# A change to a kernel

A Trainium2 kernel in Tile. Each change is traced through the code before it is run; then its result is given, and at the end why.

## The inputs

From the reference program:

~~~python
D_MODEL = 1024
BATCH = 1
SEQ = 256
DEPTH = 1
GRID_W = 64
CTX_LEN = 256
HEAD_DIM = 64
ATT_HEADS = 8
ATT_KV_HEADS = 2
ATT_GROUPS = ATT_HEADS // ATT_KV_HEADS
ATT_DIM = ATT_HEADS * HEAD_DIM
KV_DIM = ATT_KV_HEADS * HEAD_DIM
WINDOW = 128
BLOCK = 128
ROPE_BASE = 10000.0
ATT_SCALE = HEAD_DIM ** -0.5
NEG_INF = -1e30
RWKV_HEADS = 8
RWKV_DIM = RWKV_HEADS * HEAD_DIM
DECAY_LORA = 64
ICL_LORA = 64
GATE_LORA = 128
GN_EPS = 64e-5
N_EXPERTS = 32
TOP_K = 4
D_EXPERT = D_MODEL
SWIGLU_LIMIT = 7.0
SWIGLU_ALPHA = 1.702
MOE_BLOCK = 128
RMS_EPS = 1e-6
ATT_COLS = ATT_DIM + 2 * KV_DIM
RWKV_SIZES = (RWKV_DIM, RWKV_DIM, RWKV_DIM, DECAY_LORA, DECAY_LORA, ICL_LORA, ICL_LORA, GATE_LORA)
RWKV_COLS = sum(RWKV_SIZES)
RWKV_OFFSETS = tuple(int(o) for o in np.cumsum(RWKV_SIZES)[:-1])
GATE_COLS = 2 * D_MODEL
PROJ_COLS = ATT_COLS + RWKV_COLS + GATE_COLS
F32 = jnp.float32
kernel_name = 'hybrid_gqa_rwkv7_moe_diffusion_layer'
~~~

## The kernel

This version passes the check below. Parts that the changes do not touch are left out, as marked.

~~~python
import math
from contextlib import ExitStack
import concourse.bass as bass
import concourse.tile as tile
from concourse import mybir
from concourse._compat import with_exitstack
F32 = mybir.dt.float32
I32 = mybir.dt.int32
AF = mybir.ActivationFunctionType
ALU = mybir.AluOpType
PSUM = bass.MemoryType.PSUM
AX = mybir.AxisListType
D = 1024
T = 256
NE = 32
HD = 64
ATT_SCALE = HD ** -0.5
GN_EPS = 64e-5
RMS_EPS = 1e-6
LIMIT = 7.0
ALPHA = 1.702
EH = math.exp(-0.5)
SLOT = 64
K0, WL, AL, R0, V0, GL, KA, VA, Q0, G0 = 0, 4, 5, 6, 10, 14, 15, 16, 17, 22
NT_IN = 38
_PC = {}
def _layout():
    o = 0
    for name, n in (("c", 16), ("bada", 16), ("gpre", 8), ("rb", 15), ("mup", 15), ("mun", 15),
                    ("qb", 4), ("kb", 1), ("w0", 8), ("a0", 8), ("kk", 4), ("ka", 4), ("rk", 4),
                    ("lnw", 4), ("lnb", 4), ("gb", 16)):
        _PC[name] = (o, n)
        o += n
    return o
NPC = _layout()
CO = {}
def _clayout():
    o = 0
    for name, n in (("bones", 128), ("cen", 128), ("rot", 128), ("cos", 256), ("sin", 256),
                    ("am0", 128), ("am1", 128), ("sm0", 128), ("sm1", 128), ("scan", 512)):
        CO[name] = (o, n)
        o += n
    o = 2048
    for name, n in (("ident", 128), ("tri", 128), ("one", 2)):
        CO[name] = (o, n)
        o += n
    return o
NCO = _clayout()
@with_exitstack
def kernel_body(ctx: ExitStack, tc: tile.TileContext, A, out, dbg=None, stop=None):
    nc = tc.nc
    PE, V, S, G = nc.tensor, nc.vector, nc.scalar, nc.gpsimd
    dma = nc.sync.dma_start
    def mm(o, lhsT, rhs, start=True, stop=True):
        PE.matmul(o, lhsT, rhs, start=start, stop=stop)
    def show(name, ap):
        if dbg is not None and name in dbg:
            dma(dbg[name], ap)
    psum = ctx.enter_context(tc.tile_pool(name="psum", bufs=1, space=PSUM))
    heap = ctx.enter_context(tc.tile_pool(name="heap", bufs=1))
    work = ctx.enter_context(tc.tile_pool(name="work", bufs=1))
    keep = ctx.enter_context(tc.tile_pool(name="keep", bufs=1))
    dram = ctx.enter_context(tc.tile_pool(name="dram", bufs=1, space=bass.MemoryType.DRAM))
    banks = {"pm": 3, "pf": 2, "pa": 3}
    works = {"wz": 4, "we": 5}
    def view(t, shape, p0=0):
        n = 1
        for d in shape[1:]:
            n *= d
        v = t[p0:p0 + shape[0], 0:n]
        if len(shape) == 3:
            v = v.rearrange("p (a b) -> p a b", b=shape[2])
        elif len(shape) == 4:
            v = v.rearrange("p (a b c) -> p a b c", b=shape[2], c=shape[3])
        return v
    def bank(tag, shape=(128, 512)):
        return view(psum.tile([128, 512], F32, tag=tag, name=tag, bufs=banks[tag]), shape)
    def U(slot, name, shape=(128, 2048)):
        return view(heap.tile([128, 2048], F32, tag="u" + slot, name=name), shape)
    def W(tag, name, shape):
        return view(work.tile([128, 520], F32, tag=tag, name=name, bufs=works[tag]), shape)
    def small(name, n, bufs=2):
        return work.tile([128, n], F32, tag=name, name=name, bufs=bufs)
    cst2 = keep.tile([128, NCO - 2048], F32, name="cst2")
    pc = keep.tile([128, NPC], F32, name="pc")
# ... lines 86 to 99 left out
    def C(name, a=0, b=None):
        o, n = CO[name]
        t = cst
        if o >= 2048:
            t, o = cst2, o - 2048
        return t[:, o + a:o + (n if b is None else b)]
    def P(name, i=0, n=None):
        o, m = _PC[name]
        return pc[:, o + i:o + i + (1 if n is None else n)]
    ident = C("ident")
    silu = keep.tile([128, 8, 2], F32, name="silu")
    cT = keep.tile([128, 8, 32], F32, name="cT")
    G.memset(cT, 0.0)
    cv = P("c", 0, 16).rearrange("p (k r) -> p k r", r=2)
    S.activation(silu, cv, AF.Tanh, scale=0.5)
    V.tensor_scalar(silu, silu, 1.0, 0.5, op0=ALU.add, op1=ALU.mult)
    V.tensor_tensor(cT[:, :, 0:2], silu, cv, op=ALU.mult)
    def rms_scale(src, slot):
        junk = U(slot, "junk", (128, D))
        ss = small("ss", 1, 4)
        S.activation(junk, src, AF.Square, accum_out=ss)
        V.tensor_scalar(ss, ss, 1.0 / D, RMS_EPS, op0=ALU.mult, op1=ALU.add)
        S.activation(ss, ss, AF.Sqrt)
        V.reciprocal(ss, ss)
        return ss
    def mean_scale(ss):
        V.tensor_tensor(ss[:, 0:1], ss[:, 0:1], ss[:, 1:2], op=ALU.add)
        V.tensor_scalar(ss[:, 0:1], ss[:, 0:1], 1.0 / D, RMS_EPS, op0=ALU.mult, op1=ALU.add)
        S.activation(ss[:, 0:1], ss[:, 0:1], AF.Sqrt)
        V.reciprocal(ss[:, 0:1], ss[:, 0:1])
    hTs = [U(f"h{i}", f"hT{i}", (128, 4, 512)) for i in range(2)]
    def hT(k):
        return hTs[k // 4][:, k % 4, :]
    for i in range(4):
        rs = rms_scale(xin[i], "a5")
        V.tensor_scalar(xin[i], xin[i], rs, None, op0=ALU.mult)
# ... lines 136 to 143 left out
    mod = keep.tile([128, 2, 2, 4, 2], F32, name="mod")
# ... lines 145 to 172 left out
    pairs = {}
    def load_in(ti):
        p = ti // 2
        if p not in pairs:
            n = len(pairs)
            pairs[p] = U(("w0", "w1", "t0")[n if n < 3 else (n - 3) % 2], "win", (128, 2, 1024))
            dma(pairs[p], A["win"][p].rearrange("p a k c -> p a (k c)"))
        return pairs[p][:, ti % 2].rearrange("p (k c) -> p k c", c=128)
    def proj(ti, n, tag="pf", ps=None, ks=range(8)):
        w = load_in(ti)
        if ps is None:
            ps = bank(tag, (128, n))
        for k in ks:
            mm(ps, w[:, k, :], hT(k)[:, 0:n], k == 0, k == 7)
        return ps
    for ti in range(0, 6, 2):
# ... lines 189 to 192 left out
    lora = U("a1", "lora", (128, 3, 512))
# ... lines 194 to 199 left out
    if stop == "hT":
        return
    for ti in range(6):
        proj(ti, 512, ps=first[ti], ks=range(4, 8))
    dpc = keep.tile([128, 64], F32, name="dpc")
    c0, bc0, hw0, ha0, hka, oka = (dpc[:, a:b] for a, b in ((0, 15), (15, 30), (30, 38), (38, 46), (46, 50), (50, 54)))
    nkkc, qb8 = dpc[:, 54:58], dpc[:, 58:62]
    V.tensor_tensor(c0, P("mup", 0, 15), P("mun", 0, 15), op=ALU.add)
    V.tensor_scalar(c0, c0, -1.0, 1.0, op0=ALU.mult, op1=ALU.add)
    V.tensor_tensor(bc0, P("rb", 0, 15), c0, op=ALU.mult)
    V.tensor_scalar(hw0, P("w0", 0, 8), 0.5, None, op0=ALU.mult)
    V.tensor_scalar(ha0, P("a0", 0, 8), 0.5, None, op0=ALU.mult)
    V.tensor_scalar(hka, P("ka", 0, 4), 0.5, None, op0=ALU.mult)
    V.tensor_scalar(oka, P("ka", 0, 4), -0.5, 1.0, op0=ALU.mult, op1=ALU.add)
    V.tensor_scalar(nkkc, P("kk", 0, 4), -1.0, None, op0=ALU.mult)
    V.tensor_scalar(qb8, P("qb", 0, 4), ATT_SCALE, None, op0=ALU.mult)
    hgb = keep.tile([128, 16], F32, name="hgb")
    V.tensor_scalar(hgb, P("gb", 0, 16), 0.5, None, op0=ALU.mult)
    sinks = keep.tile([128, 8], F32, name="sinks")
    dma(sinks, A["sinks"].partition_broadcast(128))
    bvr = keep.tile([128, 128], F32, name="bvr")
    dma(bvr, A["bv"].partition_broadcast(128))
    ones = keep.tile([128, 128], F32, name="ones")
    G.memset(ones, 1.0)
    def shifted(ti, n, dst):
        ps = first[ti] if ti < 6 else proj(ti, n)
        ns = n // 256
        zp = W("wz", "zp", (128, 2, 258))
        G.memset(zp[:, 0:ns, 0:258:257], 0.0)
        u = W("wz", "zu", (128, 512))
        psv = ps.rearrange("p (s t) -> p s t", t=256)
        uv = u[:, 0:n].rearrange("p (s t) -> p s t", t=256)
        S.activation(zp[:, 0:ns, 1:257], psv, AF.Identity, bias=P("rb", ti))
        S.activation(uv, psv, AF.Identity, bias=bc0[:, ti:ti + 1], scale=c0[:, ti:ti + 1])
        V.scalar_tensor_tensor(uv, zp[:, 0:ns, 0:256], P("mup", ti), uv, op0=ALU.mult, op1=ALU.add)
        V.scalar_tensor_tensor(dst.rearrange("p (s t) -> p s t", t=256), zp[:, 0:ns, 2:258], P("mun", ti), uv,
                               op0=ALU.mult, op1=ALU.add)
    kf, nkk = U("a3", "kf", (128, 4, 512)), U("a4", "nkk", (128, 4, 512))
    misc = U("a2", "thal", (128, 4, 512))
    th, al, gl = misc[:, 0], misc[:, 1], misc[:, 2, 0:256]
    rks = U("a5", "rks", (128, 2, 4, 256))
    rf, ksum = rks[:, 0], rks[:, 1]
    vf = U("a6", "vf", (128, 4, 512))
    for j in range(4):
        shifted(K0 + j, 512, kf[:, j])
    shifted(WL, 512, th)
    shifted(AL, 512, al)
    for j in range(4):
        sq = W("wz", "sq", (128, 512))
        S.activation(sq, kf[:, j], AF.Square, scale=P("kk", j))
        ps = bank("pm")
        mm(ps, C("bones"), sq)
        S.activation(nkk[:, j], ps, AF.Sqrt)
    S.activation(th, th, AF.Tanh)
    for j in range(4):
        V.tensor_scalar(nkk[:, j], nkk[:, j], 1e-12, None, op0=ALU.max)
        V.reciprocal(nkk[:, j], nkk[:, j])
        V.scalar_tensor_tensor(nkk[:, j], kf[:, j], nkkc[:, j:j + 1], nkk[:, j], op0=ALU.mult, op1=ALU.mult)
    dr_mod = dram.tile([4, 1024], F32, name="drmod")
    ada = {}
    def ada_tile(b, k, slot):
        if k == 0:
            ada[b] = U("q0", "acc")
        acc = ada[b]
        w = U(slot, "wb")
        dma(w, A["wada2"][b, k])
        if k == 0:
            V.tensor_scalar(acc, w, cT[:, k, 0:1], None, op0=ALU.mult)
        else:
            V.scalar_tensor_tensor(acc, w, cT[:, k, 0:1], acc, op0=ALU.mult, op1=ALU.add)
        if k < 7:
            return
        mbg = [W("wz", "mbg", (128, 512)) for _ in range(2)]
        for i in range(2):
            dma(mbg[i], A["mrow"][b, i])
        ps = bank("pa")
        for j in range(4):
            mm(ps[32 * j:32 * j + 32], ones[:, 0:32], acc[:, j * 512:(j + 1) * 512])
        V.tensor_tensor(mbg[0], ps, mbg[0], op=ALU.add)
        V.scalar_tensor_tensor(mbg[0], mbg[0], C("one", b, b + 1), mbg[1], op0=ALU.add, op1=ALU.mult)
        dma(dr_mod[2 * b:2 * b + 2].rearrange("a (h n) -> (a h) n", n=512), mbg[0][0:128:32])
    for k in range(8):
        ada_tile(0, k, ("b0", "b1", "j0", "j1", "x0", "s1")[k % 6])
    LCP = keep.tile([128, 4, 2, 8], F32, name="LCP")
    LCl = keep.tile([64, 2, 8, 8], F32, name="LCl")
    sc0 = [U(f"s{d}", f"sc0{d}", (128, 8, 4, 64)) for d in range(2)]
    bkt0 = [U(f"b{d}", f"bkt0{d}", (128, 8, 4, 64)) for d in range(2)]
    dr_ch = dram.tile([2, 4, 128, 4, 448], F32, name="drch")
    dr_m = [dram.tile([2, 64, 8, 4, 64], F32, name=f"dm{s}") for s in range(2)]
    nfeat = [0]
    def chunks(t):
        return t.rearrange("p (c t) -> p c t", t=64)
    def feat(j, d):
        dp = slice(d * 64, d * 64 + 64)
        o = 1 - d
        i = nfeat[0]
        nfeat[0] += 1
        fac = U(f"j{i % 2}", "fac")
        bk = [view(fac[:, q * 512:(q + 1) * 512], (128, 4, 128)) for q in range(2)]
        a0 = view(fac[:, 1024:1280], (128, 4, 64))
        ax = view(fac[:, 1280:1792], (128, 4, 128))
        ps = bank("pm")
        mm(ps, lora[dp, 0, j * 128:(j + 1) * 128], th[dp])
        tm = U("t0", "tm", (128, 4, 512))
        ld, cb, ti, kfac = (tm[:, q] for q in range(4))
        S.activation(ld, ps, AF.Tanh, scale=0.5, bias=hw0[:, d * 4 + j:d * 4 + j + 1])
        G.tensor_scalar(ld, ld, -0.5 * EH, -0.5 * EH, op0=ALU.mult, op1=ALU.add)
        if d == 0:
            V.tensor_tensor_scan(cb, C("scan"), ld, 0.0, ALU.mult, ALU.add)
        else:
            V.tensor_tensor_scan(cb[:, ::-1], C("scan"), ld[:, ::-1], 0.0, ALU.mult, ALU.add)
        Ee = W("we", "Ee", (128, 8, 65))
        Ei = W("we", "Ei", (128, 8, 64))
        G.memset(Ee[:, :, 64 * d:64 * d + 1], 1.0)
        S.activation(Ee[:, :, o:o + 64], chunks(cb), AF.Exp)
        S.activation(Ei, chunks(cb), AF.Exp, scale=-1.0)
        if d == 0:
            G.tensor_copy(LCP[:, j, 0, 1:8], Ee[:, 0:7, 64])
            G.tensor_copy(LCP[:, j, 0, 0:1], Ee[:, 7:8, 64])
        else:
            G.tensor_copy(LCP[:, j, 1, 0:7], Ee[:, 1:8, 0])
            G.tensor_copy(LCP[:, j, 1, 7:8], Ee[:, 7:8, 0])
        ps = bank("pm")
        mm(ps, lora[dp, 1, j * 128:(j + 1) * 128], al[dp])
        S.activation(ti, ps, AF.Tanh, scale=0.5, bias=ha0[:, d * 4 + j:d * 4 + j + 1])
        S.activation(kfac, ti, AF.Identity, scale=hka[:, j:j + 1], bias=oka[:, j:j + 1])
        G.tensor_tensor(kfac, kfac, kf[:, j], op=ALU.mult)
        if d == 0:
            G.tensor_copy(ksum[:, j], kfac[:, 0:256])
        else:
            G.tensor_tensor(ksum[:, j], ksum[:, j], kfac[:, 0:256], op=ALU.add)
        V.scalar_tensor_tensor(ti, ti, 1.0, nkk[:, j], op0=ALU.add, op1=ALU.mult)
        tiv, kv, nkv = chunks(ti), chunks(kfac), chunks(nkk[:, j])
        Ex = Ee[:, :, d:d + 64]
        for s in range(2):
            cs = slice(4 - 4 * s, 8 - 4 * s)
            V.scalar_tensor_tensor(bk[s][:, :, 0:64], tiv[:, cs], -0.5, Ei[:, cs], op0=ALU.mult, op1=ALU.mult)
            V.tensor_tensor(bk[s][:, :, 64:128], kv[:, cs], Ei[:, cs], op=ALU.mult)
            V.tensor_tensor(a0 if s == 0 else ax[:, :, 0:64], nkv[:, cs], Ex[:, cs], op=ALU.mult)
        V.tensor_tensor(ax[:, :, 64:128], chunks(rf[:, j]), Ee[:, 0:4, o:o + 64], op=ALU.mult)
        xt = U("x0", "xt", (128, 4, 448))
        for par in range(2):
            pr = slice(par * 64, par * 64 + 64)
            h = 2 * j + par
            ps = bank("pm", (128, 4, 64))
            for c in range(4):
                mm(ps[:, c, :], bk[0][pr, c, :], a0[pr, c, :])
            V.tensor_tensor(sc0[d][:, h], ps, C(f"sm{d}", 0, 64).unsqueeze(1).to_broadcast([128, 4, 64]), op=ALU.mult)
            ps = bank("pm", (128, 4, 128))
            for c in range(4):
                mm(ps[:, c, :], bk[1][pr, c, :], ax[pr, c, :])
            V.tensor_tensor(xt[:, :, par * 128:par * 128 + 128], ps,
                            C(f"sm{d}").unsqueeze(1).to_broadcast([128, 4, 128]), op=ALU.mult)
        for s in range(2):
            ps = bank("pm", (128, 4, 128))
            for c in range(4):
                PE.transpose(ps[:, c, :], bk[s][:, c, :], ident)
            if s == 0:
                S.activation(bkt0[d][:, 2 * j:2 * j + 2].rearrange("p h c k -> p c h k"),
                             ps.rearrange("p c (h k) -> p c h k", h=2), AF.Copy)
            else:
                S.activation(xt[:, :, 256:384], ps, AF.Copy)
        dma(dr_m[0][d, :, 2 * j:2 * j + 2], sc0[d][0:64, 2 * j:2 * j + 2])
        for par in range(2):
            dma(dr_m[1][d, :, 2 * j + par], xt[0:64, :, par * 128:par * 128 + 64])
        for par in range(2):
            pr = slice(par * 64, par * 64 + 64)
            lc = LCP[pr, j, d, :].unsqueeze(2)
            G.tensor_tensor(sc0[d][0:64, 2 * j + par], a0[pr], lc[:, 4:8].to_broadcast([64, 4, 64]), op=ALU.mult)
            G.tensor_tensor(xt[0:64, :, par * 128:par * 128 + 64], ax[pr, :, 0:64],
                            lc[:, 0:4].to_broadcast([64, 4, 64]), op=ALU.mult)
        G.tensor_tensor(xt[:, :, 384:448], ax[:, :, 64:128],
                        LCP[:, j, d, 0:4].unsqueeze(2).to_broadcast([128, 4, 64]), op=ALU.mult)
        dma(dr_ch[d, :, :, j].rearrange("c p n -> p c n"), xt)
        if d == 0:
            return
        V.scalar_tensor_tensor(ksum[:, j], rf[:, j], P("rk", j), ksum[:, j], op0=ALU.mult, op1=ALU.mult)
        ps = bank("pm", (128, 256))
        mm(ps, C("bones"), ksum[:, j])
        V.tensor_tensor(ksum[:, j], ps, vf[:, j, 0:256], op=ALU.mult)
    qkv = U("q0", "qkv")
# ... lines 381 to 383 left out
    def rope(raw, dst):
        ps = bank("pf", (128, 256))
        mm(ps, C("rot"), raw)
        t = W("wz", "rt", (128, 256))
        V.tensor_tensor(t, ps, C("sin"), op=ALU.mult)
        G.tensor_tensor(dst, raw, C("cos"), op=ALU.mult)
        V.tensor_tensor(dst, dst, t, op=ALU.add)
    def att_keys():
        ps = proj(KA, 512)
        kraw = W("wz", "kraw", (128, 512))
        S.activation(kraw, ps, AF.Identity, bias=P("kb"))
        rope(kraw[:, 0:256], kT[:, 0:256])
        G.tensor_copy(kT[:, 256:512], kraw[:, 256:512])
    def att_values():
        w = load_in(VA)
        ps = bank("pf", (128, 4, 128))
        for i in range(4):
            for k in range(8):
                mm(ps[:, i, :], hT(k)[:, i * 128:(i + 1) * 128], w[:, k, :], k == 0, k == 7)
        V.tensor_tensor(vt, ps, bvr.unsqueeze(1).to_broadcast([128, 4, 128]), op=ALU.add)
    def att_queries(j):
        ps = proj(Q0 + j, 256)
        qraw = W("wz", "qraw", (128, 256))
        S.activation(qraw, ps, AF.Identity, bias=qb8[:, j:j + 1], scale=ATT_SCALE)
        rope(qraw, qT[:, j, :])
    def gate_low():
        shifted(GL, 256, gl)
        S.activation(gl, gl, AF.Tanh, scale=0.5)
        V.tensor_scalar(gl, gl, 0.5, 0.5, op0=ALU.mult, op1=ALU.add)
    shifted(R0, 256, rf[:, 0])
    shifted(V0, 512, vf[:, 0])
    for i in range(8):
        feat(i // 2, i % 2)
        ada_tile(1, i, "x1")
        j = i // 2 + 1
        if i == 6:
            gate_low()
        elif i == 7:
            att_keys()
            att_values()
            for j in range(4):
                att_queries(j)
        elif i % 2 == 0:
            shifted(R0 + j, 256, rf[:, j])
        else:
            shifted(V0 + j, 512, vf[:, j])
    bonv, ggate = ksum, rf
    for j in range(4):
        ps = bank("pm", (128, 256))
        mm(ps, lora[:, 2, j * 128:(j + 1) * 128], gl)
        S.activation(ggate[:, j, :], ps, AF.Copy)
    for par in range(2):
        G.tensor_copy(LCl[:, :, par:8:2, :].rearrange("p d j c -> p j d c"), LCP[par * 64:par * 64 + 64])
    def token_values(s, slot):
        cb0 = 4 - 4 * s
        xu = U(slot, f"xu{s}", (128, 8, 4, 64))
        for c2 in range(2):
            ps = bank("pm", (128, 4, 128))
            for j in range(4):
                PE.transpose(ps[:, j, :], vf[:, j, (cb0 + 2 * c2) * 64:(cb0 + 2 * c2 + 2) * 64], ident)
            for e in range(2):
                S.activation(xu[64:128, :, 2 * c2 + e, :],
                             ps[e * 64:e * 64 + 64].rearrange("p j (h v) -> p (j h) v", h=2), AF.Copy)
        return xu
    def inverse(s, slots):
        t1 = U(slots[0], "Mu").rearrange("l (m s t) -> l m s t", m=2, t=32)
        t2 = U(slots[1], "Xi").rearrange("l (m s t) -> l m s t", m=2, t=32)
        Mu, Mi, Xi, tp = t1[:, 0], t1[:, 1], t2[:, 0], t2[:, 1]
        Xt = Mi
        dm = dr_m[s]
        for d in range(2):
            for hf in range(2):
                l0 = d * 64 + hf * 32
                h32 = slice(hf * 32, hf * 32 + 32)
                dma((Mu if d == 0 else Mi)[l0:l0 + 32], dm[d, h32, :, :, h32].rearrange("s h c t -> (h c) s t"))
        V.tensor_copy(Mu[64:128], Mi[64:128].rearrange("l s t -> l t s"))
        G.memset(Xi, 0.0)
        G.memset(Xi.rearrange("l s t -> l (s t)")[:, 0:1024:33], 1.0)
        for p in range(31, 0, -1):
            n = 32 - p
            t = tp[:, 0:p, 0:n]
            V.tensor_tensor(t, Mu[:, 0:p, p:p + 1].to_broadcast([128, p, n]),
                            Xi[:, p:p + 1, p:32].to_broadcast([128, p, n]), op=ALU.mult)
            V.tensor_tensor(Xi[:, 0:p, p:32], Xi[:, 0:p, p:32], t, op=ALU.add)
        V.tensor_copy(Xt, Xi.rearrange("l s t -> l t s"))
        dx = dram.tile([2, 128, 32, 32], F32, name=f"dx{s}")
        dma(dx[0], Xi)
        dma(dx[1], Xt)
        return dx
    def join(s, dx, slots):
        Tt = U(slots[0], f"Tt{s}", (128, 32, 64))
        t3 = U(slots[1], "Nt")[0:64].rearrange("l (m s t) -> l m s t", m=2, t=32)
        Nt, Lo = t3[:, 0], t3[:, 1]
        G.memset(Tt[32:64, :, 0:32], 0.0)
        G.memset(Tt[64:96, :, 32:64], 0.0)
        for d in range(2):
            for hf in range(2):
                l0 = d * 64 + hf * 32
                dma(Tt[l0:l0 + 32, :, hf * 32:hf * 32 + 32], dx[d, l0:l0 + 32].rearrange("l s t -> s l t"))
            l0, r0 = d * 64 + d * 32, d * 32
            dma(Nt[r0:r0 + 32], dx[1 - d, l0:l0 + 32].rearrange("l s t -> s l t"))
            dma(Lo[r0:r0 + 32], dr_m[s][d, r0:r0 + 32, :, :, 32 - r0:64 - r0].rearrange("s h c t -> s (h c) t"))
        for q in range(2):
            Z = W("we", "Z", (128, 16, 32))
            ps = bank("pm", (128, 16, 32))
            for i in range(16):
                b = q * 16 + i
                mm(ps[32:64, i, :], Lo[0:32, b, :], Nt[0:32, b, :])
                mm(ps[64:96, i, :], Lo[32:64, b, :], Nt[32:64, b, :])
            V.tensor_copy(Z[32:64], ps[32:64])
            S.activation(Z[64:96], ps[64:96], AF.Copy)
            ps = bank("pm", (128, 16, 32))
            for i in range(16):
                b = q * 16 + i
                mm(ps[0:32, i, :], Z[32:64, i, :], Tt[32:64, b, 32:64])
                mm(ps[96:128, i, :], Z[64:96, i, :], Tt[64:96, b, 0:32])
            V.tensor_copy(Tt[0:32, q * 16:q * 16 + 16, 32:64], ps[0:32])
            S.activation(Tt[96:128, q * 16:q * 16 + 16, 0:32], ps[96:128], AF.Copy)
        return Tt
# ... lines 503 to 506 left out
    def chain_step(s, i, fac, xu, Tt, nxt, first, last):
        cb0 = 4 - 4 * s
        cs = (i, 3 - i)
        x0 = [xu[0:64, :, c, :] for c in cs]
# ... lines 511 to 518 left out
        V.tensor_copy(p1s, p1)
        ex = [None, None]
        if not first and not last:
            for d in range(2):
                ex[d] = W("we", "ex", (64, 8, 64))
                G.tensor_tensor(ex[d], x0[d], LCl[:, d, :, cb0 + cs[d]].unsqueeze(2).to_broadcast([64, 8, 64]),
                                op=ALU.mult)
        if s == 1:
            xs = W("we", "xs", (128, 2, 4, 64))
            for d in range(2):
                for par in range(2):
                    G.tensor_copy(xs[rows[par], d], xu[0:64, par:8:2, cs[d], :])
        u = bank("pm", (128, 8, 64))
# ... lines 532 to 541 left out
        def write():
            tile_n, cols_n = nxt
            for d in range(2):
                dst = tile_n[0:64, :, cols_n[d], :]
                if ex[d] is not None:
                    V.tensor_tensor(dst, xn[rows[d]], ex[d], op=ALU.add)
                elif d == 0:
                    V.tensor_copy(dst, xn[rows[d]])
                else:
                    S.activation(dst, xn[rows[d]], AF.Copy)
        if not last and i != 1:
            write()
        if s == 1:
            yp = bank("pm", (128, 2, 4, 64))
            for d in range(2):
# ... lines 557 to 566 left out
                else:
                    seen.add(c)
                    V.tensor_copy(yv, yp[:, d])
        if not last and i == 1:
            write()
    xu0 = token_values(0, "t0")
    xu1 = token_values(1, "a3")
    dx0 = inverse(0, ("j0", "j1"))
    Tt0 = join(0, dx0, ("j0", "j1"))
    def fac0(i):
        return lambda d, h: (sc0[d][:, h, (i, 3 - i)[d], :], bkt0[d][:, h, (i, 3 - i)[d], :], None, None)
    for i in range(4):
        nxt = (xu0, (i + 1, 2 - i)) if i < 3 else (xu1, (0, 3))
        chain_step(0, i, fac0(i), xu0, Tt0, nxt, i == 0, False)
    dx1 = inverse(1, ("x0", "x1"))
    Tt1 = join(1, dx1, ("x0", "x1"))
    def fac1(ct):
        def f(d, h):
            j, par = divmod(h, 2)
            t = ct[d]
            return (t[:, j, par * 128:par * 128 + 64], t[:, j, 256 + par * 64:320 + par * 64],
                    t[:, j, par * 128 + 64:par * 128 + 128], t[rows[par], j, 384:448])
        return f
    for i in range(4):
        ct = []
        for d in range(2):
            t = U((("j1", "x1"), ("b0", "b1"))[i % 2][d], "ct", (128, 4, 448))
            dma(t, dr_ch[d, (i, 3 - i)[d]])
            ct.append(t)
        chain_step(1, i, fac1(ct), xu1, Tt1, (xu1, (i + 1, 2 - i)), False, i == 3)
    show("yT", yT)
    for j in range(4):
        ps = bank("pm", (128, 256))
# ... lines 600 to 602 left out
        sq = W("we", "gsq", (128, 256))
        V.tensor_tensor(sq, cen, cen, op=ALU.mult)
# ... lines 605 to 676 left out
    dr_x2 = dram.tile([T, D], F32, name="drx2")
# ... lines 678 to 699 left out
        V.scalar_tensor_tensor(hf[i], x2[i], rs, Af, op0=ALU.mult, op1=ALU.mult)
        V.tensor_tensor(hf[i], hf[i], Sf, op=ALU.add)
# ... lines 702 to 706 left out
    wtiles = {}
    def load_weights(e, t0, t1):
        if e >= NE:
            return
        for t in range(t0, t1):
            slot = wring[nw[0] % len(wring)]
            nw[0] += 1
            w = U(slot, "wx", (128, 2, 1024) if t >= 8 else (128, 2048))
            dma(w, A["wgu"][e, t] if t < 8 else A["wdn"][e, t - 8])
            wtiles[e, t] = w
# ... lines 717 to 723 left out
    rt = keep.tile([128, 2, 4, NE], F32, name="rt")
# ... lines 725 to 732 left out
        ps = bank("pm", (128, NE))
# ... lines 734 to 746 left out
        ps = bank("pm", (128, NE))
# ... lines 748 to 752 left out
    ps = bank("pm", (32, NE))
# ... lines 754 to 757 left out
    V.tensor_tensor(lg, lg, mask, op=ALU.mult)
    V.tensor_reduce(gs, lg, AX.X, ALU.add)
    V.reciprocal(gs, gs)
    V.tensor_tensor(gate, lg, gs.unsqueeze(2).to_broadcast([128, 2, NE]), op=ALU.mult)
    cnt = keep.tile([1, NE], I32, name="cnt")
# ... lines 763 to 767 left out
    iota = keep.tile([128, SLOT], F32, name="iota")
    G.iota(iota, pattern=[[1, SLOT]], base=0, channel_multiplier=0, allow_small_or_imprecise_dtypes=True)
# ... lines 770 to 774 left out
    def start_y():
        for i in range(2):
            ps = bank("pf", (32, 128))
            PE.transpose(ps, gate[:, i], ident)
            gT = W("wz", "gT", (32, 128))
            V.tensor_copy(gT, ps)
            for h in range(2):
                ps = bank("pa")
                mm(ps, gT, bdn[:, h * 512:(h + 1) * 512])
                V.tensor_copy(y[:, i, h * 512:(h + 1) * 512], ps)
# ... lines 785 to 798 left out
    def gather(oh, n, dst):
        w = n * SLOT
        per = 512 // w
        for k0 in range(0, 8, per):
            ps = bank("pa", (128, per, w))
            for k in range(per):
                for i in range(2):
                    mm(ps[:, k, :], hf[i][:, (k0 + k) * 128:(k0 + k + 1) * 128], oh[:, i], i == 0, i == 1)
            S.activation(dst[:, k0:k0 + per], ps, AF.Copy)
    def ffn_up(e, wg, xT, W):
# ... lines 809 to 827 left out
        V.tensor_scalar(g, g, LIMIT, None, op0=ALU.min)
        V.tensor_scalar(u, u, LIMIT, -LIMIT, op0=ALU.min, op1=ALU.max)
        sg = W("wz", "sgm", (128, 8, 64))
        S.activation(sg, g, AF.Tanh, scale=0.5 * ALPHA)
        V.scalar_tensor_tensor(sg, sg, 1.0, g, op0=ALU.add, op1=ALU.mult)
        hT = W("wz", "hT", (128, 4, 2, 64))
        V.scalar_tensor_tensor(hT.rearrange("p b h s -> p (b h) s"), u, 1.0, sg, op0=ALU.add, op1=ALU.mult)
        return hT
    def ffn_down(wd, hT, yt, par):
        dn = bank("pa")
        for b in range(4):
# ... lines 839 to 844 left out
        pr = slice(par * 64, par * 64 + 64)
        for n in range(2):
            ro = (n ^ par) * 64
            S.activation(yt[n][pr], dn[ro:ro + 64], AF.Copy, scale=0.5)
    def token_gates(og, cols, rows, W):
        ps = bank("pf", (128, 2, 128))
        for i in range(2):
            PE.transpose(ps[0:rows, i], og[:, i, cols], ident)
        gt = W("wz", "gt", (128, 2, 128))
        S.activation(gt[0:rows], ps[0:rows], AF.Copy)
        return gt
    def combine(og, cols, rows, yt, W):
        gt = token_gates(og, cols, rows, W)
        for i in range(2):
            for n in range(2):
                ps = bank("pa")
                mm(ps, gt[0:rows, i], yt[n][0:rows])
                V.tensor_tensor(y[:, i, n * 512:(n + 1) * 512], ps, y[:, i, n * 512:(n + 1) * 512], op=ALU.add)
    place = {"gus0": 0, "sgm": 0, "y10": 0, "gus1": 1, "hT": 1, "f0": 2, "y11": 2, "x1": 3, "f1": 3, "gt": 3}
    dr_h = dram.tile([2, 128, 512], F32, name="drh")
    def SW(tag, name, shape):
        return view(scr[:, place[name]], shape)
    def spill_up(e, wg, b):
        with tc.If(cvs[e] > b * SLOT):
            if b < 3:
                spill_up(e, wg, b + 1)
            o1, _ = one_hot(e, 1, b * SLOT)
            x1 = SW("", "x1", (128, 8, 64))
            gather(o1, 1, x1)
            hT = ffn_up(e, wg, x1, SW)
            if b > 1:
                dma(dr_h[b - 2], hT.rearrange("p b h s -> p (b h s)"))
    def spill_down(e, wd, b):
        with tc.If(cvs[e] > b * SLOT):
            _, g1 = one_hot(e, 1, b * SLOT)
            hT = SW("", "hT", (128, 4, 2, 64))
            if b > 1:
                dma(hT.rearrange("p b h s -> p (b h s)"), dr_h[b - 2])
            y1 = [SW("", f"y1{n}", (128, 512)) for n in range(2)]
            ffn_down(wd, hT, y1, 0)
            combine(g1, slice(0, 64), 64, y1, SW)
            if b < 3:
                spill_down(e, wd, b + 1)
# ... lines 888 to 897 left out
        par = e % 2
# ... lines 899 to 938 left out
def pack(inputs):
    import numpy as np
    f = np.float32
    g = {k: np.asarray(v) for k, v in inputs.items()}
    def cols(v):
        return np.asarray(v).reshape(-1, 128).T
    o = {}
    o["xc"] = np.concatenate([g["x"][0], g["ctx"][0]], 0)
    qperm = np.concatenate([np.arange(h * 64, h * 64 + 64) for j in range(4) for h in (j, j + 4)])
    rw = 768
    order = [rw + 512 + 128 * j + np.arange(128) for j in range(4)]
    order += [rw + 1536 + np.arange(128), rw + 1664 + np.arange(128)]
    order += [rw + 128 * j + np.arange(128) for j in range(4)]
    order += [rw + 1024 + 128 * j + np.arange(128) for j in range(4)]
    order += [rw + 1792 + np.arange(128)]
    order += [512 + np.arange(128), 640 + np.arange(128)]
    order += [qperm[128 * j:128 * j + 128] for j in range(4)]
    order += [2688 + np.arange(128)]
    order += [2688 + 128 * j + np.arange(128) for j in range(16)]
    order = np.concatenate(order)
    w_in, b_in = g["w_in"][0], g["b_in"][0]
    o["win"] = w_in[:, order].reshape(8, 128, NT_IN // 2, 2, 128).transpose(2, 1, 3, 0, 4)
    bt = b_in[order].reshape(NT_IN, 128).T
    rwt = (order[:15 * 128] - rw)
    parts = {
        "c": np.stack([cols(g["c"][0]), cols(g["c_ctx"])], -1).reshape(128, 16),
        "bada": cols(g["b_ada"][0][:2048]),
        "gpre": cols(g["g_pre_mix"][0]),
        "rb": bt[:, 0:15], "mup": cols(g["mu_prev"][0][rwt]), "mun": cols(g["mu_next"][0][rwt]),
        "qb": bt[:, Q0:Q0 + 4], "kb": bt[:, KA:KA + 1],
        "w0": np.concatenate([cols(g["w0_f"][0]), cols(g["w0_b"][0])], 1),
        "a0": np.concatenate([cols(g["a0_f"][0]), cols(g["a0_b"][0])], 1),
        "kk": cols(g["k_k"][0]), "ka": cols(g["k_a"][0]), "rk": cols(g["r_k"][0].reshape(-1)),
        "lnw": cols(g["ln_x_w"][0]), "lnb": cols(g["ln_x_b"][0]),
        "gb": bt[:, G0:G0 + 16],
    }
# ... lines 975 to 983 left out
    cst = np.zeros((128, NCO), f)
    def put(name, v):
        a, n = CO[name]
        cst[:, a:a + n] = v
# ... lines 988 to 1009 left out
    incl = (i >= 64)[None, :]
    put("sm0", np.where(incl, s64 <= t64, s64 < t64))
    put("sm1", np.where(incl, s64 >= t64, s64 > t64))
    put("tri", i[:, None] < i[None, :])
    put("scan", np.broadcast_to((np.arange(512) % 64 != 0), (128, 512)))
    one = np.zeros((128, 2), f)
    one[[0, 32], 1] = 1.0
    put("one", one)
    o["cst"] = cst
    mr = np.zeros((2, 2, 128, 512), f)
# ... lines 1020 to 1040 left out
def kernel(**inputs):
# ... lines 1042 to 1045 left out
    for name, a in pack(inputs).items():
        arrays[f"in_{name}_dram"] = a
        args[name] = nc.dram_tensor(f"in_{name}_dram", a.shape, mybir.dt.from_np(a.dtype), kind="ExternalInput").ap()
    out = nc.dram_tensor("out_0_dram", (T, D), F32, kind="ExternalOutput").ap()
# ... lines 1050 to 1054 left out
~~~

## The check

Each version is built for the chip and then run in the instruction-level simulator with its race detector on. The run must end, and the outputs must be finite and agree with the reference within bounds. A version can fail by a data race, a semaphore race, a deadlock, NaN or inf, wrong values, a read of memory that it has not written, or a refusal by the build. The simulator fills memory that was never written with NaN and refuses most reads of bytes that still belong to an earlier tile. Tile gives a tile its slot at its first write; tiles of one tag take their slots in the order in which the code first writes them, while other ready work may be reordered; a deadlock over slots is found when the kernel is built.

## Change 1, to the kernel above

~~~diff
--- before.py
+++ after.py
@@ -21,12 +21,12 @@
 ALPHA = 1.702
 EH = math.exp(-0.5)
 SLOT = 64
-K0, WL, AL, R0, V0, GL, KA, VA, Q0, G0 = 0, 4, 5, 6, 10, 14, 15, 16, 17, 22
+K0, WL, AL, V0, KA, VA, R0, GL, Q0, G0 = 0, 4, 5, 6, 10, 11, 12, 16, 17, 22
 NT_IN = 38
 _PC = {}
 def _layout():
     o = 0
-    for name, n in (("c", 16), ("bada", 16), ("gpre", 8), ("rb", 15), ("mup", 15), ("mun", 15),
+    for name, n in (("c", 16), ("bada", 16), ("gpre", 8), ("rb", 17), ("mup", 17), ("mun", 17),
                     ("qb", 4), ("kb", 1), ("w0", 8), ("a0", 8), ("kk", 4), ("ka", 4), ("rk", 4),
                     ("lnw", 4), ("lnb", 4), ("gb", 16)):
         _PC[name] = (o, n)
@@ -37,7 +37,7 @@
 def _clayout():
     o = 0
     for name, n in (("bones", 128), ("cen", 128), ("rot", 128), ("cos", 256), ("sin", 256),
-                    ("am0", 128), ("am1", 128), ("sm0", 128), ("sm1", 128), ("scan", 512)):
+                    ("am0", 128), ("am1", 128), ("sm0", 128), ("sm1", 128), ("scan", 256), ("hb", 128)):
         CO[name] = (o, n)
         o += n
     o = 2048
@@ -201,12 +201,12 @@
         return
     for ti in range(6):
         proj(ti, 512, ps=first[ti], ks=range(4, 8))
-    dpc = keep.tile([128, 64], F32, name="dpc")
-    c0, bc0, hw0, ha0, hka, oka = (dpc[:, a:b] for a, b in ((0, 15), (15, 30), (30, 38), (38, 46), (46, 50), (50, 54)))
-    nkkc, qb8 = dpc[:, 54:58], dpc[:, 58:62]
-    V.tensor_tensor(c0, P("mup", 0, 15), P("mun", 0, 15), op=ALU.add)
+    dpc = keep.tile([128, 66], F32, name="dpc")
+    c0, bc0, hw0, ha0, hka, oka = (dpc[:, a:b] for a, b in ((0, 17), (17, 34), (34, 42), (42, 50), (50, 54), (54, 58)))
+    nkkc, qb8 = dpc[:, 58:62], dpc[:, 62:66]
+    V.tensor_tensor(c0, P("mup", 0, 17), P("mun", 0, 17), op=ALU.add)
     V.tensor_scalar(c0, c0, -1.0, 1.0, op0=ALU.mult, op1=ALU.add)
-    V.tensor_tensor(bc0, P("rb", 0, 15), c0, op=ALU.mult)
+    V.tensor_tensor(bc0, P("rb", 0, 17), c0, op=ALU.mult)
     V.tensor_scalar(hw0, P("w0", 0, 8), 0.5, None, op0=ALU.mult)
     V.tensor_scalar(ha0, P("a0", 0, 8), 0.5, None, op0=ALU.mult)
     V.tensor_scalar(hka, P("ka", 0, 4), 0.5, None, op0=ALU.mult)
@@ -244,22 +244,26 @@
         shifted(K0 + j, 512, kf[:, j])
     shifted(WL, 512, th)
     shifted(AL, 512, al)
+    ps = bank("pm")
     for j in range(4):
         sq = W("wz", "sq", (128, 512))
         S.activation(sq, kf[:, j], AF.Square, scale=P("kk", j))
+        mm(ps[32 * j:32 * j + 32], C("bones", 0, 128)[:, 0:128:4], sq)
+    nrm = W("wz", "nrm", (128, 512))
+    S.activation(nrm, ps, AF.Sqrt)
+    S.activation(th, th, AF.Tanh)
+    V.tensor_scalar(nrm, nrm, 1e-12, None, op0=ALU.max)
+    for r in range(2):
+        V.reciprocal(nrm[:, r * 256:(r + 1) * 256], nrm[:, r * 256:(r + 1) * 256])
+    for j in range(4):
         ps = bank("pm")
-        mm(ps, C("bones"), sq)
-        S.activation(nkk[:, j], ps, AF.Sqrt)
-    S.activation(th, th, AF.Tanh)
-    for j in range(4):
-        V.tensor_scalar(nkk[:, j], nkk[:, j], 1e-12, None, op0=ALU.max)
-        V.reciprocal(nkk[:, j], nkk[:, j])
-        V.scalar_tensor_tensor(nkk[:, j], kf[:, j], nkkc[:, j:j + 1], nkk[:, j], op0=ALU.mult, op1=ALU.mult)
+        mm(ps, C("hb")[32 * j:32 * j + 32], nrm[32 * j:32 * j + 32])
+        V.scalar_tensor_tensor(nkk[:, j], kf[:, j], nkkc[:, j:j + 1], ps, op0=ALU.mult, op1=ALU.mult)
     dr_mod = dram.tile([4, 1024], F32, name="drmod")
     ada = {}
     def ada_tile(b, k, slot):
         if k == 0:
-            ada[b] = U("q0", "acc")
+            ada[b] = U(("q0", "x0")[b], "acc")
         acc = ada[b]
         w = U(slot, "wb")
         dma(w, A["wada2"][b, k])
@@ -282,6 +286,7 @@
         ada_tile(0, k, ("b0", "b1", "j0", "j1", "x0", "s1")[k % 6])
     LCP = keep.tile([128, 4, 2, 8], F32, name="LCP")
     LCl = keep.tile([64, 2, 8, 8], F32, name="LCl")
+    G.memset(LCP[:, :, :, 0:1], 1.0)
     sc0 = [U(f"s{d}", f"sc0{d}", (128, 8, 4, 64)) for d in range(2)]
     bkt0 = [U(f"b{d}", f"bkt0{d}", (128, 8, 4, 64)) for d in range(2)]
     dr_ch = dram.tile([2, 4, 128, 4, 448], F32, name="drch")
@@ -289,87 +294,79 @@
     nfeat = [0]
     def chunks(t):
         return t.rearrange("p (c t) -> p c t", t=64)
-    def feat(j, d):
+    def feat(s, j, d):
         dp = slice(d * 64, d * 64 + 64)
+        tk = slice(256 - 256 * s, 512 - 256 * s)
         o = 1 - d
         i = nfeat[0]
         nfeat[0] += 1
-        fac = U(f"j{i % 2}", "fac")
-        bk = [view(fac[:, q * 512:(q + 1) * 512], (128, 4, 128)) for q in range(2)]
-        a0 = view(fac[:, 1024:1280], (128, 4, 64))
-        ax = view(fac[:, 1280:1792], (128, 4, 128))
-        ps = bank("pm")
-        mm(ps, lora[dp, 0, j * 128:(j + 1) * 128], th[dp])
-        tm = U("t0", "tm", (128, 4, 512))
-        ld, cb, ti, kfac = (tm[:, q] for q in range(4))
-        S.activation(ld, ps, AF.Tanh, scale=0.5, bias=hw0[:, d * 4 + j:d * 4 + j + 1])
+        buf = U(f"j{i % 2}", "fac")
+        bk = view(buf[:, 0:512], (128, 4, 128))
+        ax = view(buf[:, 512:1024], (128, 4, 64 + 64 * s)) if s else view(buf[:, 512:768], (128, 4, 64))
+        ld, cb, ti, kfac = (buf[:, 1024 + q * 256:1280 + q * 256] for q in range(4))
+        ps = bank("pm", (128, 2, 256))
+        mm(ps[:, 0], lora[dp, 0, j * 128:(j + 1) * 128], th[dp, tk])
+        mm(ps[:, 1], lora[dp, 1, j * 128:(j + 1) * 128], al[dp, tk])
+        S.activation(ld, ps[:, 0], AF.Tanh, scale=0.5, bias=hw0[:, d * 4 + j:d * 4 + j + 1])
+        S.activation(ti, ps[:, 1], AF.Tanh, scale=0.5, bias=ha0[:, d * 4 + j:d * 4 + j + 1])
         G.tensor_scalar(ld, ld, -0.5 * EH, -0.5 * EH, op0=ALU.mult, op1=ALU.add)
         if d == 0:
             V.tensor_tensor_scan(cb, C("scan"), ld, 0.0, ALU.mult, ALU.add)
         else:
             V.tensor_tensor_scan(cb[:, ::-1], C("scan"), ld[:, ::-1], 0.0, ALU.mult, ALU.add)
-        Ee = W("we", "Ee", (128, 8, 65))
-        Ei = W("we", "Ei", (128, 8, 64))
+        E = W("we", "E", (128, 520))
+        Ee, Ei = view(E[:, 0:260], (128, 4, 65)), view(E[:, 260:516], (128, 4, 64))
         G.memset(Ee[:, :, 64 * d:64 * d + 1], 1.0)
         S.activation(Ee[:, :, o:o + 64], chunks(cb), AF.Exp)
         S.activation(Ei, chunks(cb), AF.Exp, scale=-1.0)
-        if d == 0:
-            G.tensor_copy(LCP[:, j, 0, 1:8], Ee[:, 0:7, 64])
-            G.tensor_copy(LCP[:, j, 0, 0:1], Ee[:, 7:8, 64])
-        else:
-            G.tensor_copy(LCP[:, j, 1, 0:7], Ee[:, 1:8, 0])
-            G.tensor_copy(LCP[:, j, 1, 7:8], Ee[:, 7:8, 0])
-        ps = bank("pm")
-        mm(ps, lora[dp, 1, j * 128:(j + 1) * 128], al[dp])
-        S.activation(ti, ps, AF.Tanh, scale=0.5, bias=ha0[:, d * 4 + j:d * 4 + j + 1])
+        n = 4 - s
+        G.tensor_copy(LCP[:, j, d, 4 * s + 1:4 * s + 1 + n], Ee[:, 0:n, 64] if d == 0 else Ee[:, ::-1, 0][:, 0:n])
         S.activation(kfac, ti, AF.Identity, scale=hka[:, j:j + 1], bias=oka[:, j:j + 1])
-        G.tensor_tensor(kfac, kfac, kf[:, j], op=ALU.mult)
-        if d == 0:
-            G.tensor_copy(ksum[:, j], kfac[:, 0:256])
-        else:
-            G.tensor_tensor(ksum[:, j], ksum[:, j], kfac[:, 0:256], op=ALU.add)
-        V.scalar_tensor_tensor(ti, ti, 1.0, nkk[:, j], op0=ALU.add, op1=ALU.mult)
-        tiv, kv, nkv = chunks(ti), chunks(kfac), chunks(nkk[:, j])
+        G.tensor_tensor(kfac, kfac, kf[:, j, tk], op=ALU.mult)
+        if s == 1:
+            if d == 0:
+                G.tensor_copy(ksum[:, j], kfac)
+            else:
+                G.tensor_tensor(ksum[:, j], ksum[:, j], kfac, op=ALU.add)
+        V.scalar_tensor_tensor(ti, ti, 1.0, nkk[:, j, tk], op0=ALU.add, op1=ALU.mult)
         Ex = Ee[:, :, d:d + 64]
-        for s in range(2):
-            cs = slice(4 - 4 * s, 8 - 4 * s)
-            V.scalar_tensor_tensor(bk[s][:, :, 0:64], tiv[:, cs], -0.5, Ei[:, cs], op0=ALU.mult, op1=ALU.mult)
-            V.tensor_tensor(bk[s][:, :, 64:128], kv[:, cs], Ei[:, cs], op=ALU.mult)
-            V.tensor_tensor(a0 if s == 0 else ax[:, :, 0:64], nkv[:, cs], Ex[:, cs], op=ALU.mult)
-        V.tensor_tensor(ax[:, :, 64:128], chunks(rf[:, j]), Ee[:, 0:4, o:o + 64], op=ALU.mult)
-        xt = U("x0", "xt", (128, 4, 448))
+        V.scalar_tensor_tensor(bk[:, :, 0:64], chunks(ti), -0.5, Ei, op0=ALU.mult, op1=ALU.mult)
+        V.tensor_tensor(bk[:, :, 64:128], chunks(kfac), Ei, op=ALU.mult)
+        V.tensor_tensor(ax[:, :, 0:64], chunks(nkk[:, j, tk]), Ex, op=ALU.mult)
+        if s == 1:
+            V.tensor_tensor(ax[:, :, 64:128], chunks(rf[:, j]), Ee[:, :, o:o + 64], op=ALU.mult)
+            xt = U("x0", "xt", (128, 4, 448))
+        w = 64 + 64 * s
         for par in range(2):
             pr = slice(par * 64, par * 64 + 64)
             h = 2 * j + par
-            ps = bank("pm", (128, 4, 64))
+            ps = bank("pm", (128, 4, w))
             for c in range(4):
-                mm(ps[:, c, :], bk[0][pr, c, :], a0[pr, c, :])
-            V.tensor_tensor(sc0[d][:, h], ps, C(f"sm{d}", 0, 64).unsqueeze(1).to_broadcast([128, 4, 64]), op=ALU.mult)
-            ps = bank("pm", (128, 4, 128))
-            for c in range(4):
-                mm(ps[:, c, :], bk[1][pr, c, :], ax[pr, c, :])
-            V.tensor_tensor(xt[:, :, par * 128:par * 128 + 128], ps,
-                            C(f"sm{d}").unsqueeze(1).to_broadcast([128, 4, 128]), op=ALU.mult)
-        for s in range(2):
-            ps = bank("pm", (128, 4, 128))
-            for c in range(4):
-                PE.transpose(ps[:, c, :], bk[s][:, c, :], ident)
-            if s == 0:
-                S.activation(bkt0[d][:, 2 * j:2 * j + 2].rearrange("p h c k -> p c h k"),
-                             ps.rearrange("p c (h k) -> p c h k", h=2), AF.Copy)
-            else:
-                S.activation(xt[:, :, 256:384], ps, AF.Copy)
-        dma(dr_m[0][d, :, 2 * j:2 * j + 2], sc0[d][0:64, 2 * j:2 * j + 2])
-        for par in range(2):
-            dma(dr_m[1][d, :, 2 * j + par], xt[0:64, :, par * 128:par * 128 + 64])
+                mm(ps[:, c, :], bk[pr, c, :], ax[pr, c, :])
+            V.tensor_tensor(sc0[d][:, h] if s == 0 else xt[:, :, par * 128:par * 128 + 128], ps,
+                            C(f"sm{d}", 0, w).unsqueeze(1).to_broadcast([128, 4, w]), op=ALU.mult)
+        ps = bank("pm", (128, 4, 128))
+        for c in range(4):
+            PE.transpose(ps[:, c, :], bk[:, c, :], ident)
+        lc = LCP[:, j, d, 4 * s:4 * s + 4]
+        if d == 1:
+            lc = lc[:, ::-1]
+        lc = lc.unsqueeze(2)
+        if s == 0:
+            S.activation(bkt0[d][:, 2 * j:2 * j + 2].rearrange("p h c k -> p c h k"),
+                         ps.rearrange("p c (h k) -> p c h k", h=2), AF.Copy)
+            dma(dr_m[0][d, :, 2 * j:2 * j + 2], sc0[d][0:64, 2 * j:2 * j + 2])
+            for par in range(2):
+                pr = slice(par * 64, par * 64 + 64)
+                G.tensor_tensor(sc0[d][0:64, 2 * j + par], ax[pr], lc[pr].to_broadcast([64, 4, 64]), op=ALU.mult)
+            return
+        S.activation(xt[:, :, 256:384], ps, AF.Copy)
         for par in range(2):
             pr = slice(par * 64, par * 64 + 64)
-            lc = LCP[pr, j, d, :].unsqueeze(2)
-            G.tensor_tensor(sc0[d][0:64, 2 * j + par], a0[pr], lc[:, 4:8].to_broadcast([64, 4, 64]), op=ALU.mult)
-            G.tensor_tensor(xt[0:64, :, par * 128:par * 128 + 64], ax[pr, :, 0:64],
-                            lc[:, 0:4].to_broadcast([64, 4, 64]), op=ALU.mult)
-        G.tensor_tensor(xt[:, :, 384:448], ax[:, :, 64:128],
-                        LCP[:, j, d, 0:4].unsqueeze(2).to_broadcast([128, 4, 64]), op=ALU.mult)
+            dma(dr_m[1][d, :, 2 * j + par], xt[0:64, :, par * 128:par * 128 + 64])
+            G.tensor_tensor(xt[0:64, :, par * 128:par * 128 + 64], ax[pr, :, 0:64], lc[pr].to_broadcast([64, 4, 64]),
+                            op=ALU.mult)
+        G.tensor_tensor(xt[:, :, 384:448], ax[:, :, 64:128], lc.to_broadcast([128, 4, 64]), op=ALU.mult)
         dma(dr_ch[d, :, :, j].rearrange("c p n -> p c n"), xt)
         if d == 0:
             return
@@ -406,34 +403,41 @@
         qraw = W("wz", "qraw", (128, 256))
         S.activation(qraw, ps, AF.Identity, bias=qb8[:, j:j + 1], scale=ATT_SCALE)
         rope(qraw, qT[:, j, :])
+    def last_state(s):
+        a, b = (5 * s, 5 + 3 * s)
+        for par in range(2):
+            G.tensor_copy(LCl[:, :, par:8:2, a:b].rearrange("p d j c -> p j d c"),
+                          LCP[par * 64:par * 64 + 64, :, :, a:b])
     def gate_low():
         shifted(GL, 256, gl)
         S.activation(gl, gl, AF.Tanh, scale=0.5)
         V.tensor_scalar(gl, gl, 0.5, 0.5, op0=ALU.mult, op1=ALU.add)
-    shifted(R0, 256, rf[:, 0])
-    shifted(V0, 512, vf[:, 0])
     for i in range(8):
-        feat(i // 2, i % 2)
+        feat(0, i // 2, i % 2)
         ada_tile(1, i, "x1")
-        j = i // 2 + 1
-        if i == 6:
+        if i < 4:
+            shifted(V0 + i, 512, vf[:, i])
+        elif i == 4:
+            att_keys()
+        elif i == 5:
+            att_values()
+        else:
+            shifted(R0 + i - 6, 256, rf[:, i - 6])
+    last_state(0)
+    for i in range(8):
+        feat(1, i // 2, i % 2)
+        if i < 4 and i % 2 == 0:
+            shifted(R0 + 2 + i // 2, 256, rf[:, 2 + i // 2])
+        elif i == 3:
             gate_low()
-        elif i == 7:
-            att_keys()
-            att_values()
-            for j in range(4):
-                att_queries(j)
-        elif i % 2 == 0:
-            shifted(R0 + j, 256, rf[:, j])
-        else:
-            shifted(V0 + j, 512, vf[:, j])
+        elif i > 3:
+            att_queries(i - 4)
+    last_state(1)
     bonv, ggate = ksum, rf
     for j in range(4):
         ps = bank("pm", (128, 256))
         mm(ps, lora[:, 2, j * 128:(j + 1) * 128], gl)
         S.activation(ggate[:, j, :], ps, AF.Copy)
-    for par in range(2):
-        G.tensor_copy(LCl[:, :, par:8:2, :].rearrange("p d j c -> p j d c"), LCP[par * 64:par * 64 + 64])
     def token_values(s, slot):
         cb0 = 4 - 4 * s
         xu = U(slot, f"xu{s}", (128, 8, 4, 64))
@@ -521,7 +525,7 @@
         if not first and not last:
             for d in range(2):
                 ex[d] = W("we", "ex", (64, 8, 64))
-                G.tensor_tensor(ex[d], x0[d], LCl[:, d, :, cb0 + cs[d]].unsqueeze(2).to_broadcast([64, 8, 64]),
+                G.tensor_tensor(ex[d], x0[d], LCl[:, d, :, 4 * s + i].unsqueeze(2).to_broadcast([64, 8, 64]),
                                 op=ALU.mult)
         if s == 1:
             xs = W("we", "xs", (128, 2, 4, 64))
@@ -571,15 +575,15 @@
             write()
     xu0 = token_values(0, "t0")
     xu1 = token_values(1, "a3")
-    dx0 = inverse(0, ("j0", "j1"))
-    Tt0 = join(0, dx0, ("j0", "j1"))
+    dx0 = inverse(0, ("z0", "x1"))
+    Tt0 = join(0, dx0, ("z0", "x1"))
     def fac0(i):
         return lambda d, h: (sc0[d][:, h, (i, 3 - i)[d], :], bkt0[d][:, h, (i, 3 - i)[d], :], None, None)
     for i in range(4):
         nxt = (xu0, (i + 1, 2 - i)) if i < 3 else (xu1, (0, 3))
         chain_step(0, i, fac0(i), xu0, Tt0, nxt, i == 0, False)
-    dx1 = inverse(1, ("x0", "x1"))
-    Tt1 = join(1, dx1, ("x0", "x1"))
+    dx1 = inverse(1, ("j0", "j1"))
+    Tt1 = join(1, dx1, ("j0", "j1"))
     def fac1(ct):
         def f(d, h):
             j, par = divmod(h, 2)
@@ -590,7 +594,7 @@
     for i in range(4):
         ct = []
         for d in range(2):
-            t = U((("j1", "x1"), ("b0", "b1"))[i % 2][d], "ct", (128, 4, 448))
+            t = U((("x0", "j1"), ("b0", "b1"))[i % 2][d], "ct", (128, 4, 448))
             dma(t, dr_ch[d, (i, 3 - i)[d]])
             ct.append(t)
         chain_step(1, i, fac1(ct), xu1, Tt1, (xu1, (i + 1, 2 - i)), False, i == 3)
@@ -948,10 +952,10 @@
     rw = 768
     order = [rw + 512 + 128 * j + np.arange(128) for j in range(4)]
     order += [rw + 1536 + np.arange(128), rw + 1664 + np.arange(128)]
+    order += [rw + 1024 + 128 * j + np.arange(128) for j in range(4)]
+    order += [512 + np.arange(128), 640 + np.arange(128)]
     order += [rw + 128 * j + np.arange(128) for j in range(4)]
-    order += [rw + 1024 + 128 * j + np.arange(128) for j in range(4)]
     order += [rw + 1792 + np.arange(128)]
-    order += [512 + np.arange(128), 640 + np.arange(128)]
     order += [qperm[128 * j:128 * j + 128] for j in range(4)]
     order += [2688 + np.arange(128)]
     order += [2688 + 128 * j + np.arange(128) for j in range(16)]
@@ -959,12 +963,13 @@
     w_in, b_in = g["w_in"][0], g["b_in"][0]
     o["win"] = w_in[:, order].reshape(8, 128, NT_IN // 2, 2, 128).transpose(2, 1, 3, 0, 4)
     bt = b_in[order].reshape(NT_IN, 128).T
-    rwt = (order[:15 * 128] - rw)
+    rwt = order[:17 * 128] - rw
+    shift = [np.where(rwt < 0, f(0), g[n][0][np.maximum(rwt, 0)]) for n in ("mu_prev", "mu_next")]
     parts = {
         "c": np.stack([cols(g["c"][0]), cols(g["c_ctx"])], -1).reshape(128, 16),
         "bada": cols(g["b_ada"][0][:2048]),
         "gpre": cols(g["g_pre_mix"][0]),
-        "rb": bt[:, 0:15], "mup": cols(g["mu_prev"][0][rwt]), "mun": cols(g["mu_next"][0][rwt]),
+        "rb": bt[:, 0:17], "mup": cols(shift[0]), "mun": cols(shift[1]),
         "qb": bt[:, Q0:Q0 + 4], "kb": bt[:, KA:KA + 1],
         "w0": np.concatenate([cols(g["w0_f"][0]), cols(g["w0_b"][0])], 1),
         "a0": np.concatenate([cols(g["a0_f"][0]), cols(g["a0_b"][0])], 1),
@@ -1011,7 +1016,8 @@
     put("sm0", np.where(incl, s64 <= t64, s64 < t64))
     put("sm1", np.where(incl, s64 >= t64, s64 > t64))
     put("tri", i[:, None] < i[None, :])
-    put("scan", np.broadcast_to((np.arange(512) % 64 != 0), (128, 512)))
+    put("scan", np.broadcast_to((np.arange(256) % 64 != 0), (128, 256)))
+    put("hb", (i[:, None] % 32 == 16 * (i[None, :] // 64)))
     one = np.zeros((128, 2), f)
     one[[0, 32], 1] = 1.0
     put("one", one)
~~~

### Trace

1. The diff in order.
   - Tile indices are renumbered: V0=6, KA=10, VA=11, R0=12, GL=16, Q0=17. `rb`/`mup`/`mun` grow to 17 columns. `scan` shrinks to 256 and `hb` (128) is added.
   - `dpc` becomes 66 wide.
   - Norms are packed in one `pm` bank and `nrm` (`wz`), then spread by `hb` matmuls.
   - `acc` of b=1 moves from `q0` to `x0`. `LCP[..., 0:1]` is preset.
   - `feat(s, j, d)` handles one half; `tm` in `t0` is gone and `E` holds both exponentials. `LCP` is indexed by step.
   - `last_state`, two loops over i, and `LCl[..., 4*s+i]` are new.
   - Slots move: `z0`,`x1` for inverse/join 0; `j0`,`j1` for inverse/join 1; `x0`,`j1` for `ct`.
   - `pack` gets the new order, zeroed shifts, and the `scan` and `hb` values.

2. Does `order` match the indices? K takes 0-3, then 4 and 5. V (`rw + 1024`) takes 6-9, 512 and 640 take 10 and 11, R (`rw + 128*j`) takes 12-15, 1792 takes 16, queries take 17-20, the filler takes 21 and gates start at 22. All agree. `rwt` for tiles 10 and 11 is 512-768 = -256 and up, hence `np.maximum` and zero. The highest index is 1792+127 = 1919, the last of 1920 columns.

3. Constants: 384 + 512 + 256 + 256 + 256 + 128 = 1792, below the 2048 where `cst2` starts, so `hb` sits at 1664:1792 in `cst`. `dpc`: 17, 34, 42, 50, 54, 58, 62, 66 are its ends, with no overlap.

4. Norm packing. `C("bones", 0, 128)[:, 0:128:4]` gives 32 columns: 0..60 for the first head, 64..124 for the second (assuming `bones` is the 64-block matrix; its values are left out). Output rows 32j..32j+15 hold head 0, and the next 16 hold head 1. Four j fill all 128 rows, so `S.activation(nrm, ps, AF.Sqrt)` reads no unwritten row. Does a `start` of one j spoil another? By the Trainium skill's PSUM page, a first matmul clears bits, not data, in the quadrants it writes, and nothing here accumulates later.

5. Spreading: `hb[k,m]` is `k % 32 == 16*(m//64)`. For j=3, rows 96:128 of both operands contract and row m gets `nrm[96 + 16*(m//64)]`, the right head. Is a start at 96 legal? The TensorE page lists 0/32/64/96. Different row tiles of one tiling mode must not write one bank and quadrant together: each j takes a new `pm` tile, and j=3 reuses j=0's bank only after Vector's read of it. The Vector op has one PSUM tensor, `ps`. `kf`, `nkkc` and the result are SBUF. The product with `-kk` matches the old sign.

6. `load_in` ring. Pairs 0,1,2 take w0,w1,t0. Pair 3 (V0,V1) takes w0 at i=0, pair 4 w1 at i=2, pair 5 (KA,VA) w0 at i=4, and pair 6 (R0,R1) w1 at i=6. Then pair 7 takes w0, pair 8 (GL,Q0) w1, pair 9 w0 and pair 10 w1. Each pair is finished before the pair two later is requested (pair 0 only before pair 3, which takes its slot), so no slot cycle appears.

7. `q0`/`x0`. `acc` b=0 ends with `ada_tile(0,7)`. `qkv` may now be written at i=4 while `acc` b=1 is alive until i=7; the latter is in `x0`, whose earlier tile was the `wb` of k=4. `xt` first takes `x0` in `feat(1,0,0)`, after `ada_tile(1,7)` in the code. No circular wait arises.

8. `feat` buffer: `bk` 0:512, `ax` 512:768 or 512:1024, and the four work rows 1024:2048. `E` uses 260+256 = 516 of 520. The scratch in `t0` is gone; `t0` goes from pair 2 directly to `xu0`. The two low-rank matmuls share one bank in disjoint columns and the same row tile. Both start flags only overwrite, and neither accumulates.

9. Is `LCP` complete on each read?
   - s=0: n=4 writes positions 1:5, and position 0 holds the memset 1.0. `lc` is 0:4, all written.
   - s=1: n=3 writes 5:8. `lc` is 4:8, with 4 from `feat(0, j, d)`.
   - d=1 stores `Ee[:, ::-1, 0][:, 0:n]`, chunks 3,2,1(,0), in positions 1.. and reverses `lc`, so chunk c meets position 3-c.
   - The old d=0 chunk 0 used chunk 7's decay. The new position 4 is local chunk 3 of the context, which is that same chunk.
   - The old d=1 chunk 3 used chunk 4's, which is local chunk 0, also position 4.
   - Position 0 formerly held another finite decay; it multiplies the initial state of the chain. How `chain_step` treats it at `first` is left out.

10. `last_state(0)` copies 0:5 after all s=0 calls, `last_state(1)` copies 5:8. The chain reads `4*s+i`: 1,2,3 at s=0 and 4,5,6 at s=1, all present and in the chain's own order for both directions.

11. Producers: `rf[0]` and `rf[1]` come at i=6,7, `rf[2]` after `feat(1,0,0)`, and `rf[3]` after `feat(1,1,0)`. First reads are `feat(1,2,0)` (i=4) and `feat(1,3,0)` (i=6). `vf[3]` is written at i=3 of the first loop, before `ksum` uses it. `gl` is written at i=3 of the second loop, before `ggate`. `ggate` overwrites `rf` only after the last `feat`.

12. Overwrites in place: `dma(dr_m[0]...)` and `dma(dr_m[1]...)` read before the GpSimd multiplies in the text, so the tracked write-after-read holds. The s=0 call returns before `ksum` and `xt`. GpSimd touches no PSUM in the new lines.

13. Slots later. Inverse 0 puts `Mu` in `z0` and `Xi` in `x1`, then `Tt0` in `z0` and `Nt` in `x1`; the last `wb` of `x1` is done. Inverse 1 follows the last `fac` tiles in j0/j1; `Tt1` lives in j0, and `ct` uses x0, j1, b0, b1, never j0. `Nt` in j1 ends with join 1. `b0`/`b1` free after chain 0.

14. Who else holds `z0`? No printed line names it. Twenty printed-before heap tags take 160 KiB, and the `wz` and `we` tiles of work take 9 × 2080 B; the full sum cannot be formed because lines are left out. That stays an unresolved residue: neither a long-lived holder nor an overflow is shown.

15. Weighing: indices, masks, decay positions and slot order all hold. The riskiest new access is the s=1 read of `LCP` position 4, closed by `4 * s + 1 + n` with n=4 at s=0, which writes it in the first loop. The remaining doubt is slot `z0` in unseen lines. The forecast is a pass.

Verdict before the run: it passes the check (chance of passing: 79 in 100).

### Result

The version passed the check.

## Why change 1 passed

A near version deadlocked:

~~~text
DeadlockException: Deadlock detected!
Tile wu2_3212 (needed by I-3216, InstDMACopy from kernel.py::663) is waiting for a slot of tag 'uh0' of pool 'heap' (bufs=1); all of that tag's slots are held by hT0_96.
Tile wu3_3213 (needed by I-3217, InstDMACopy from kernel.py::663) is waiting for a slot of tag 'uh1' of pool 'heap' (bufs=1); all of that tag's slots are held by hT1_97.
Tile wx_3440 (needed by I-3441, InstDMACopy from kernel.py::719) is waiting for a slot of tag 'uc' of pool 'heap' (bufs=1); all of that tag's slots are held by cst_89.
[cut]
~~~

From that version to this one (the hunks that bear on the fault; 2 others are left out):

~~~diff
--- before.py
+++ after.py
@@ -22,10 +22,10 @@
 EH = math.exp(-0.5)
 SLOT = 64
-K0, WL, AL, R0, V0, GL, KA, VA, Q0, G0 = 0, 4, 5, 6, 10, 14, 15, 16, 17, 22
+K0, WL, AL, V0, KA, VA, R0, GL, Q0, G0 = 0, 4, 5, 6, 10, 11, 12, 16, 17, 22
 NT_IN = 38
 _PC = {}
 def _layout():
     o = 0
-    for name, n in (("c", 16), ("bada", 16), ("gpre", 8), ("rb", 15), ("mup", 15), ("mun", 15),
+    for name, n in (("c", 16), ("bada", 16), ("gpre", 8), ("rb", 17), ("mup", 17), ("mun", 17),
                     ("qb", 4), ("kb", 1), ("w0", 8), ("a0", 8), ("kk", 4), ("ka", 4), ("rk", 4),
                     ("lnw", 4), ("lnb", 4), ("gb", 16)):
@@ -953,8 +953,8 @@
     order = [rw + 512 + 128 * j + np.arange(128) for j in range(4)]
     order += [rw + 1536 + np.arange(128), rw + 1664 + np.arange(128)]
+    order += [rw + 1024 + 128 * j + np.arange(128) for j in range(4)]
+    order += [512 + np.arange(128), 640 + np.arange(128)]
     order += [rw + 128 * j + np.arange(128) for j in range(4)]
-    order += [rw + 1024 + 128 * j + np.arange(128) for j in range(4)]
     order += [rw + 1792 + np.arange(128)]
-    order += [512 + np.arange(128), 640 + np.arange(128)]
     order += [qperm[128 * j:128 * j + 128] for j in range(4)]
     order += [2688 + np.arange(128)]
~~~

The easiest place to break was the weight ring in `load_in`. It keeps `pairs[p]` for later use, yet gives slots by `("w0", "w1", "t0")[n if n < 3 else (n - 3) % 2]`. From the fourth pair requested on, a pair must therefore see its last reader before the second next new pair is first written. The line that keeps this is `K0, WL, AL, V0, KA, VA, R0, GL, Q0, G0 = 0, 4, 5, 6, 10, 11, 12, 16, 17, 22`, with the matching `order`. The pairs are then first requested as 3, 4, 5, 6, 7, 8, 9, 10, alternating w0 and w1, and none is revisited after its slot must pass on.

The near version kept R0=6, V0=10, GL=14, KA=15, VA=16. The same loops then request pairs 5, 6, 7, 8, 3, 4. Pair 7 (GL, KA) sits in w0 and pair 3 (R0, R1) needs w0, but `gate_low` reads pair 7 only later. Its `pf` bank comes after the R tiles' banks, so the circle closes. Pair 8 (VA, Q0) in w1 blocks pair 4 likewise.

The cut message shows only slots held by `hT0_96`, `hT1_97` and `cst_89`. These are likely downstream, since later projections and features still read them. The rule comes from the code and the stated first-write order of slots.

On a chip. No chip run of this version is shown, and a pass in the simulator leaves that open.

The trace in hindsight. The forecast was right. Step 6 decided it: it listed the ring and found "Each pair is finished before the pair two later is requested", which recounts correctly for pairs 1 through 10. Step 2 supplied the matching `order`. Step 6 did not say that the renumbering is what keeps the ring monotone. Steps 9 and 14 rested partly on left-out lines, namely the chain's first step and the holders of `z0`. The pass settles both within the check: position 0 of `LCP` does no harm, and the space and slots suffice.

To carry over. When work is reordered over paired tiles kept in a two-slot ring, list the pairs by first request and check that each pair's last reader comes before the request that reuses its slot.
